# A change to a kernel

A Trainium2 kernel in raw Bass. Each change is traced through the code before it is run; then its result is given, and at the end why.

## The inputs

From the reference program:

~~~python
D_MODEL = 1024
BATCH = 1
SEQ = 128
DEPTH = 1
DEC_BATCH = 1
DEC_SEQ = 1024
PAST_LEN = 256
GRID_W = 64
A_HEADS = 4
A_HEAD_DIM = 64
A_WIDTH = A_HEADS * A_HEAD_DIM
CHUNK = 128
POOL_WINDOWS = (2, 4, 8, 16)
POOL_GROUP = 64
B_WIDTH = len(POOL_WINDOWS) * POOL_GROUP
C_HEADS = 8
QK_NOPE = 64
QK_ROPE = 32
V_DIM = 64
Q_LORA = 384
KV_LORA = 256
C_WIDTH = C_HEADS * V_DIM
MIX_WIDTH = A_WIDTH + B_WIDTH + C_WIDTH
ROPE_AXIS = QK_ROPE // 2
ROPE_THETA = 10000.0
Q_BLOCK = 128
ATTN_SCALE = (QK_NOPE + QK_ROPE) ** -0.5
OFF_U = 0
OFF_V = OFF_U + A_WIDTH
OFF_P = OFF_V + A_WIDTH
OFF_CQ = OFF_P + B_WIDTH
OFF_CKV = OFF_CQ + Q_LORA
OFF_KR = OFF_CKV + KV_LORA
PROJ_COLS = OFF_KR + QK_ROPE
N_EXPERTS = 16
EXPERT_FF = 1024
EC_CAPACITY = 2
NORM_EPS = 1e-6
kernel_name = "hybrid_diffusion_ec_mla_step"
_drawn_inputs = setup_inputs
def setup_inputs(seed: int = 0) -> dict:
    key = jax.random.key(seed)
    ks = jax.random.split(key, 26)
    f32 = jnp.float32
    def nrm(k, shape, scale):
        return jax.random.normal(k, shape, f32) * scale
    return {
        "x_prompt": nrm(ks[0], (BATCH, SEQ, D_MODEL), 1.0),
        "x_sample": nrm(ks[1], (DEC_BATCH, DEC_SEQ, D_MODEL), 1.0),
        "cache_ckv": nrm(ks[2], (DEC_BATCH, DEPTH, PAST_LEN, KV_LORA), 1.0),
        "cache_krope": nrm(ks[3], (DEC_BATCH, DEPTH, PAST_LEN, QK_ROPE), 1.0),
        "c": nrm(ks[4], (DEC_BATCH, D_MODEL), 1.0),
        "c_ctx": nrm(ks[5], (D_MODEL,), 1.0),
        "w_ada": nrm(ks[6], (DEPTH, D_MODEL, 6 * D_MODEL), 0.5 * D_MODEL ** -0.5),
        "b_ada": nrm(ks[7], (DEPTH, 6 * D_MODEL), 0.01),
        "norm1_g": 1.0 + nrm(ks[8], (DEPTH, D_MODEL), 0.05),
        "norm2_g": 1.0 + nrm(ks[9], (DEPTH, D_MODEL), 0.05),
        "w_in": nrm(ks[10], (DEPTH, D_MODEL, PROJ_COLS), D_MODEL ** -0.5),
        "w_s": nrm(ks[11], (DEPTH, A_HEADS, CHUNK, CHUNK), CHUNK ** -0.5),
        "b_s": 1.0 + nrm(ks[12], (DEPTH, A_HEADS, CHUNK), 0.1),
        "w_pool": nrm(ks[13], (DEPTH, len(POOL_WINDOWS), POOL_GROUP, POOL_GROUP), POOL_GROUP ** -0.5),
        "pool_scale": 1.0 + nrm(ks[14], (DEPTH, B_WIDTH), 0.1),
        "q_norm_g": 1.0 + nrm(ks[15], (DEPTH, Q_LORA), 0.05),
        "w_qb": nrm(ks[16], (DEPTH, Q_LORA, C_HEADS * (QK_NOPE + QK_ROPE)), Q_LORA ** -0.5),
        "kv_norm_g": 1.0 + nrm(ks[17], (DEPTH, KV_LORA), 0.05),
        "w_kvb": nrm(ks[18], (DEPTH, KV_LORA, C_HEADS * (QK_NOPE + V_DIM)), KV_LORA ** -0.5),
        "w_out": nrm(ks[19], (DEPTH, MIX_WIDTH, D_MODEL), MIX_WIDTH ** -0.5),
        "w_router": nrm(ks[20], (DEPTH, D_MODEL, N_EXPERTS), D_MODEL ** -0.5),
        "w_e1": nrm(ks[21], (DEPTH, N_EXPERTS, D_MODEL, EXPERT_FF), D_MODEL ** -0.5),
        "w_e3": nrm(ks[22], (DEPTH, N_EXPERTS, D_MODEL, EXPERT_FF), D_MODEL ** -0.5),
        "w_e2": nrm(ks[23], (DEPTH, N_EXPERTS, EXPERT_FF, D_MODEL), EXPERT_FF ** -0.5),
        "final_norm_g": 1.0 + nrm(ks[24], (D_MODEL,), 0.05),
    }
def setup_inputs(seed=0):
    import zlib
    import numpy as np
    out = dict(_drawn_inputs(seed))
    spreads = {}
    factors = {'cache_ckv': 8.0,
     'cache_krope': 8.0,
     'b_ada': 4.416,
     'norm2_g': 5.258,
     'b_s': 4.629,
     'pool_scale': 4.017,
     'q_norm_g': 8.0}
    for name, (base, spread) in spreads.items():
        noise = np.random.default_rng([zlib.crc32(name.encode()), seed]).standard_normal(out[name].shape)
        drawn = base * np.exp(spread * noise) if base else spread * noise
        out[name] = __import__('jax').numpy.asarray(drawn.astype(out[name].dtype))
    for name, factor in factors.items():
        out[name] = (out[name] * factor).astype(out[name].dtype)
    return out
~~~

## The kernel

This version passes the check below. Parts that the changes do not touch are left out, as marked.

~~~python
from contextlib import ExitStack
import numpy as np
import concourse.bass as bass
from concourse import mybir
ALU = mybir.AluOpType
ACT = mybir.ActivationFunctionType
F32 = mybir.dt.float32
U32 = mybir.dt.uint32
AX_X = mybir.AxisListType.X
P = 128
D = 1024
KD = D // P
NS, NPR = 1024, 128
T = NS + NPR
NT = T // P
# ... lines 16 to 20 left out
HEADS, NOPE, ROPE, VD = 8, 64, 32, 64
# ... lines 22 to 25 left out
NE, FF = 16, 1024
# ... lines 27 to 30 left out
EPS = 1e-6
# ... lines 32 to 36 left out
PICKED = T + 1124
V_N1, V_N2, V_C, V_PS, V_QN, V_KN, V_ROWS = 0, 8, 16, 32, 34, 37, 39
def tables():
    eye_ones = np.concatenate([np.eye(P), np.ones((P, P))], 1).astype(np.float32)
    inv = np.zeros((P, 2, FLAT), np.float32)
    for g, w in enumerate((2, 4, 8, 16)):
# ... lines 43 to 47 left out
    axis = ROPE // 2
    freq = (1.0 / (10000.0 ** (np.arange(0, axis, 2, dtype=np.float32) / axis))).astype(np.float32)
# ... lines 50 to 53 left out
    for r in range(ROPE):
        ang = pos[r // axis] * freq[r % 8]
        cos[r, :NS] = np.cos(ang)
        sin[r, :NS] = np.sin(ang) * (-1.0 if r % axis < 8 else 1.0)
# ... lines 58 to 66 left out
def plan_jobs():
    jobs = [("vecs", "D"), ("w_s", "D")]
    jobs += [("h", g, k, "DA"[k % 2]) for g in range(3) for k in range(KD)]
    jobs += [("ada", 0, "D"), ("mod", 0, "D")]
    jobs += [("va", t, "A") for t in range(NT)]
    jobs += [("u", 0, g, "A") for g in range(3)]
    jobs += [("ada", 1, "D"), ("u", 1, 0, "A"), ("mod", 1, "D")] + [("g1", c, hf, "D") for c in range(2) for hf in range(2)]
    jobs += [("u", 1, g, "A") for g in (1, 2)]
    pin = [("pin", m, g, "D") for m in range(2) for g in range(3)]
    jobs += [("ada", 2, "D"), pin[0], ("mod", 2, "D")] + pin[1:]
    latent = [("ckv", m, g, "D") for g in range(3) for m in range(2)]
    latent += [("cq", m, g, "D") for g in range(3) for m in range(3)] + [("kr", 0, "D")]
    gates = [("gate", m, g, "D") for m in range(2) for g in range(3)]
    for n, job in enumerate(latent):
        jobs.append(job)
        if n and latent[n - 1][:2] in (("ckv", 1), ("cq", 2)):
            jobs.append(("sskv" if latent[n - 1][0] == "ckv" else "ssq", latent[n - 1][2], "D"))
        if job[0] == "cq" and gates:
            jobs.append(gates.pop(0))
    jobs += [("kr", g, "D") for g in (1, 2)]
    jobs += [("pool", m, g, "A") for m in range(2) for g in range(3)]
    jobs += [("cache_c", "D"), ("cache_r", "D"), ("new", "D")]
    return jobs
def build(nc, x_prompt, x_sample, cache_ckv, cache_krope, c, c_ctx, w_ada, b_ada, norm1_g, norm2_g,
          w_in, w_s, b_s, w_pool, pool_scale, q_norm_g, w_qb, kv_norm_g, w_kvb, w_out, w_router,
          w_e1, w_e3, w_e2, final_norm_g, eye_ones, inv_count, q_rope, k_rope, flip_count,
          y_prompt, y_sample, new_ckv, new_krope):
    JOBS = plan_jobs()
    NUM = {j[:-1]: n for n, j in enumerate(JOBS)}
    OUT = [sum(j[-1] == JOBS[n][-1] for j in JOBS[:n + 1]) for n in range(len(JOBS))]
    ctx = ExitStack()
    with ctx:
        def sb(name, shape, dt=F32):
            return ctx.enter_context(nc.sbuf_tensor(name, shape, dt))
        def sem(name):
            return ctx.enter_context(nc.semaphore(name))
        ps = ctx.enter_context(nc.psum_tensor("ps", [P, 8, 512], F32))
        bank = [ps[:, b, :] for b in range(8)]
        wreg = sb("wreg", [P, 24576])
# ... lines 106 to 108 left out
        def view(region, at, *dims):
            n = int(np.prod(dims))
            v = region[:, at:at + n]
            if len(dims) == 2:
                return v.rearrange("p (a b) -> p a b", a=dims[0])
            if len(dims) == 3:
                return v.rearrange("p (a b c) -> p a b c", a=dims[0], b=dims[1])
            return v
        w_in_sb = view(wreg, 0, KD, COLS)
        ada_ring = [view(wreg, 11520 + s * 2048, 2048) for s in range(RING)]
        pin = view(wreg, 11520, 2, FLAT)
        win_sum = [view(wreg, 13888 + s * FLAT, FLAT) for s in range(4)]
        cqT = view(wreg, 18624, 3, T)
        q_mul = view(wreg, 22080, T)
        kr_mul = view(wreg, 23232, T)
        qT = view(wreg, 0, 2, T)
        kT = view(wreg, 2304, 2, ALLK)
        v_sb = view(wreg, 5120, 11, P)
        new_out = view(wreg, 6528, KVL + NOPE)
        cache_c = view(wreg, 6848, 2, KVL)
        cache_r = view(wreg, 7360, 2, P)
        w_out_sb = view(wreg, 8192, KD, D)
        x_again = [view(wreg, 16384 + s * D, D) for s in range(2)]
        x2 = [view(wreg, 18432 + s * D, D) for s in range(2)]
        x2n = [view(wreg, 20480 + s * D, D) for s in range(2)]
# ... lines 134 to 140 stand in the diff
        wq_raw = view(hreg, 7680, 3, 2 * QK)
        wq = view(hreg, 8256, 3, 2, P)
        h2T = hT
        y_rows = [view(hreg, s * D, D) for s in range(2)]
        x2_p = view(hreg, 2048, D)
        pick_p = view(hreg, 3072, PSLOTS)
        pick_gate = view(hreg, 3328, PSLOTS)
        pick_gate_T = view(hreg, 3584, 2, P)
        diag_idx = view(hreg, 3840, PSLOTS)
        final_row = view(hreg, 4096, D)
        ypT = view(hreg, YPT, KD, PSLOTS)
        y_p = [view(hreg, 7168 + s * D, D) for s in range(2)]
        diag_gate = view(hreg, 7168, PSLOTS)
        x_sb = view(mreg, 0, NT, D)
# ... lines 155 to 158 left out
        x_rows = [view(mreg, s * D, D) for s in range(2)]
# ... lines 160 to 164 left out
        fin_squares = [view(mreg, s * D, D) for s in range(2)]
# ... lines 166 to 177 left out
        picked = view(creg, PICKED, NE)
# ... lines 179 to 188 left out
        g1_rows = sb("g1_rows", [P, 2, D])
# ... lines 190 to 201 left out
        pick_s = sb("pick_s", [P, NE], U32)
        idx_g = [sb(f"idx_g{s}", [P, 1], U32) for s in range(2)]
        idx_s = sb("idx_s", [P, 1], U32)
        ss_x, rs_x, rx = stat[:, 0:9], stat[:, 9:18], stat[:, 18:27]
        a_max, a_neg, a_sum, a_rec = (stat[:, 28 + 4 * s:32 + 4 * s] for s in range(4))
        ss2, rs2 = stat[:, 44:46], stat[:, 46:48]
        x2_dram = nc.dram_tensor("x2_rows", [NS, D], F32, kind="Internal").ap()
        xn_dram = nc.dram_tensor("xn_rows", [NS, D], F32, kind="Internal").ap()
        def tok_rows(sample, prompt, t):
            return sample[0, t * P:(t + 1) * P, :] if t < NT - 1 else prompt[0]
# ... lines 212 to 244 left out
            "flip_in", "list_ok", "flip_mm", "turned_ok", "merged", "picks_mm", "picks_ok", "r_step"))
        diag_ok, row_mm, onehot_ok, xp_mm, xp_ok, turn_mm, pgt_ok, x2p_in = (sem(s) for s in (
            "diag_ok", "row_mm", "onehot_ok", "xp_mm", "xp_ok", "turn_mm", "pgt_ok", "x2p_in"))
        xp_put, yp_mm, yp_out, prompt_mm, prompt_ok = (sem(s) for s in (
            "xp_put", "yp_mm", "yp_out", "prompt_mm", "prompt_ok"))
        w1_in = [sem(f"w1_in{s}") for s in range(2)]
        w3_in = [sem(f"w3_in{s}") for s in range(2)]
        w2_in = [sem(f"w2_in{s}") for s in range(2)]
        idx_ok, sidx_ok = sem("idx_ok"), sem("sidx_ok")
        rows_in = [sem(f"rows_in{s}") for s in range(2)]
        h_mm, silu_ok, hid_ok, y_mm, y_out, tr_mm, tr_out = (sem(s) for s in (
# ... lines 256 to 265 stand in the diff
            if JOBS[n][0] == "ada":
                eng.wait_ge(ada_mm, (JOBS[n][1] + 1) * KD)
            else:
                eng.wait_ge(job_mm, sum(j[0] != "ada" for j in JOBS[:n + 1]))
        block = ctx.enter_context(nc.Block())
        @block.sync
        def _(sp):
            sp.dma_start(const[:], eye_ones).then_inc(const_in, 16)
            for row, src, n in ((V_N1, norm1_g[0], 8), (V_N2, norm2_g[0], 8), (V_C, c[0], 8), (V_C + 8, c_ctx, 8),
                                (V_PS, pool_scale[0], 2), (V_QN, q_norm_g[0], 3), (V_KN, kv_norm_g[0], 2)):
                sp.dma_start(vecs[row:row + n, :], src.rearrange("(n p) -> n p", p=P)).then_inc(vecs_in, 16)
            sp.dma_start(ws_raw, w_s[0].rearrange("h p q -> p h q")).then_inc(ws_in, 16)
            for t in range(NT):
                sp.dma_start(x_sb[:, t, :], tok_rows(x_sample, x_prompt, t)).then_inc(x_in[t], 16)
# ... lines 280 to 293 left out
            for s, (a, z) in enumerate(((OFF_V, OFF_P), (0, OFF_V), (OFF_P, COLS))):
# ... lines 295 to 331 left out
            for t in range(2):
                sp.dma_start(x_again[t], tok_rows(x_sample, x_prompt, t)).then_inc(xa_in[t], 16)
# ... lines 334 to 347 left out
            for t in range(NT):
                s = t % 2
                sp.wait_ge(x2_ok, t + 1)
                if t < NT - 1:
                    sp.dma_start(x2_dram[t * P:(t + 1) * P, :], x2[s]).then_inc(x2_st[s], 16)
                if t + 2 < NT:
                    sp.dma_start(x_again[s], tok_rows(x_sample, x_prompt, t + 2)).then_inc(xa_in[s], 16)
# ... lines 355 to 362 left out
            sp.dma_start(x2_p, x2[0]).then_inc(x2p_in, 16)
            sp.dma_start(final_row, final_norm_g.rearrange("(a d) -> a d", a=1).to_broadcast([P, D])).then_inc(frow_in, 16)
# ... lines 365 to 370 left out
                sp.dma_start(w2[s], w_e2[0, 0, s * 512:(s + 1) * 512, :].rearrange(
                    "(k p) f -> p k f", p=P)).then_inc(w2_in[s], 16)
            with sp.Fori(0, NE - 1) as e:
                for s in range(2):
                    sp.wait_ge(h_mm, e * 16 + 8 * s + 8)
                    sp.dma_start(w1[s], w_e1[0, bass.ds(e + 1, 1), :, s * 512:(s + 1) * 512].rearrange(
                        "e (k p) f -> p (e k) f", p=P)).then_inc(w1_in[s], 16)
                    sp.dma_start(w3[s], w_e3[0, bass.ds(e + 1, 1), :, s * 512:(s + 1) * 512].rearrange(
                        "e (k p) f -> p (e k) f", p=P)).then_inc(w3_in[s], 16)
                sp.wait_ge(y_mm, e * 8 + 8)
# ... lines 381 to 393 stand in the diff
                g0, gn = GROUPS[g]
                for k in range(KD):
                    mm = pe.matmul(bank[n % 8][:, 0:gn], w_in_sb[:, k, w_at + m * P:w_at + (m + 1) * P],
                                   hT[:, k, g0:g0 + gn], start=(k == 0), stop=(k == KD - 1))
                return mm
            def ada_part(r, ks):
                o = bank[NUM[("ada", r)] % 8]
                pe.wait_ge(cond_ok, 1)
                for k in ks:
                    ch = r * KD + k
# ... lines 404 to 409 left out
            for n, job in enumerate(JOBS):
# ... lines 411 to 422 left out
                elif kind == "w_s":
# ... lines 424 to 426 left out
                elif kind == "ada":
                    ada_part(job[1], range(4 if job[1] else 0, KD))
                elif kind == "mod":
# ... lines 430 to 432 left out
                elif kind == "g1":
# ... lines 434 to 437 left out
                elif kind == "h":
# ... lines 439 to 441 left out
                    for a, t in enumerate(GTILES[g]):
                        mm = pe.transpose(o[:, a * P:(a + 1) * P], x_sb[:, t, k * P:(k + 1) * P], ident)
                elif kind == "va":
# ... lines 445 to 453 left out
                elif kind == "u":
                    pe.wait_ge(w_in_in[1], 16)
                    mm = project(n, 0, job[1], job[2])
                elif kind == "pin":
                    pe.wait_ge(w_in_in[2], 16)
                    mm = project(n, OFF_P, job[1], job[2])
                elif kind == "ckv":
                    mm = project(n, OFF_CKV, job[1], job[2])
                elif kind == "cq":
                    mm = project(n, OFF_CQ, job[1], job[2])
                elif kind in ("sskv", "ssq"):
# ... lines 465 to 474 left out
                elif kind == "kr":
# ... lines 476 to 482 left out
                elif kind == "gate":
# ... lines 484 to 487 left out
                    for a, t in enumerate(GTILES[g]):
# ... lines 489 to 492 left out
                elif kind == "pool":
# ... lines 494 to 499 left out
                elif kind == "cache_c":
# ... lines 501 to 505 left out
                elif kind == "cache_r":
                    for s in range(2):
                        mm = pe.transpose(o[:, s * P:(s + 1) * P], cache_r[:, s, :], ident)
                elif kind == "new":
# ... lines 510 to 516 left out
            last = len(JOBS) - 1
            for n in range(last - 7, last + 1):
# ... lines 519 to 556 left out
            def keys_values(i):
                pe.wait_ge(wkv_in, i * 64 + 64)
                for g, (k0, kn) in enumerate(K_GROUPS):
# ... lines 560 to 570 left out
            def attend(i, fill):
# ... lines 572 to 580 left out
                def weigh(t, half):
                    if t < NT - 1:
                        pe.wait_ge(t_out, i * 50 + turns_before(2 * t + 1, 1 + half) + 1)
                        tiles = range(5 * half, 5 * half + 5)
# ... lines 585 to 587 left out
                    if t > 0 and half == 0:
# ... lines 589 to 623 left out
            def out_proj(x, ks=range(KD)):
                t, hf = divmod(x, 2)
                if ks[0] == 0:
# ... lines 627 to 633 left out
                    elif x >= 4:
                        pe.wait_ge(o_out, x - 3)
                    elif x >= 2:
# ... lines 637 to 645 left out
            with pe.Fori(0, 3) as i:
# ... lines 647 to 674 left out
            def by_expert(g):
# ... lines 676 to 678 left out
                for a, t in enumerate(R_TILES[g]):
                    mm = pe.transpose(bank[(0, 0, 3)[g]][0:NE, a * P:(a + 1) * P], prob_e[:, t, :], ident)
                mm.then_inc(back_mm, 1)
            for t in range(2, 8):
# ... lines 683 to 691 left out
                elif t == 5:
# ... lines 693 to 715 left out
            for a, x in enumerate((diag_idx, diag_gate)):
# ... lines 717 to 726 left out
            for half in range(2):
                mm = pe.transpose(bank[5][:, half * P:(half + 1) * P], pick_gate[:, half * P:(half + 1) * P], ident)
# ... lines 729 to 731 left out
            for a, x in enumerate((list_val, list_idx_f)):
# ... lines 733 to 743 left out
            def gathered(half, b, k, q, first=False):
                if k == 0:
                    pe.wait_ge(rows_in[b], half * 16 + 16)
                if not (first and k < 2):
                    pe.wait_ge(tr_out, q - 1)
                o = bank[6 + k % 2]
                pe.transpose(o[:, 0:CAPS], x_rows[b][:, k * P:(k + 1) * P], ident).then_inc(tr_mm, 1)
            def back(e, k, q):
                if k == 0:
                    pe.wait_ge(y_out, e * 8 + 8)
                pe.wait_ge(tr_out, q - 1)
                o = bank[6 + k % 2]
                pe.transpose(o[:, 0:P], yT[:, k, :], ident).then_inc(tr_mm, 1)
            def expert(half, b, first=False, final=False):
                e = half * 2 + b
                pe.wait_ge(xp_put, e + 1)
                for f in range(8):
                    s = f // 4
                    if f % 4 == 0:
                        pe.wait_ge(w1_in[s], e * 16 + 16)
                        pe.wait_ge(w3_in[s], e * 16 + 16)
                    for w, o, freed in ((w1, bank[f % 2], silu_ok), (w3, bank[2 + f % 2], hid_ok)):
                        if not (first and f < 2):
                            pe.wait_ge(freed, e * 8 + f - 1)
                        for k in range(KD):
                            if f == 0 and w is w1 and k in (0, KD - 1):
                                pe.wait_ge(tr_out, e * 16 + (8 if first else 0) - (k == 0))
# ... lines 771 to 778 stand in the diff
                    if not (first and dm < 2):
                        pe.wait_ge(y_out, e * 8 + dm - 1)
                    for f in range(8):
                        if dm == 0 and f % 4 == 0:
                            pe.wait_ge(w2_in[f // 4], e * 16 + 16)
                        if dm == 0 and f in (0, 7):
                            pe.wait_ge(hid_ok, e * 8 + 7 + f // 7)
                        mm = pe.matmul(bank[4 + dm % 2][:, 0:CAP], w2[f // 4][:, f % 4, dm * P:(dm + 1) * P],
                                       hidT[:, f, :], start=(f == 0), stop=(f == 7))
                    mm.then_inc(y_mm, 1)
# ... lines 789 to 791 left out
            for k in range(KD):
                gathered(0, 0, k, k, first=True)
            expert(0, 0, first=True)
            with pe.Fori(0, NE // 2 - 1) as i2:
                expert(i2, 1)
                expert(i2 + 1, 0)
            expert(NE // 2 - 1, 1, final=True)
            for k in range(KD):
                back(NE - 1, k, NE * 16 - 8 + k)
            for half in range(2):
                for k in range(KD):
                    mm = pe.transpose(bank[2 * half + k // 4][:, k % 4 * P:(k % 4 + 1) * P],
                                      ypT[:, k, half * P:(half + 1) * P], ident)
                mm.then_inc(yp_mm, 1)
            for half in range(2):
                pe.wait_ge(yp_out, half + 1)
                for hf in range(2):
                    mm = pe.matmul(bank[4 + hf], pick_gate_T[:, half, :], y_p[half][:, hf * 512:(hf + 1) * 512],
                                   start=(half == 0), stop=(half == 1))
            mm.then_inc(prompt_mm, 1)
        @block.scalar
        def _(act):
# ... lines 814 to 818 left out
            for t in range(NT):
                act.wait_ge(x_in[t], 16)
                a = act.activation(hreg[:, t * D:(t + 1) * D], x_sb[:, t, :], ACT.Square, accum_out=ss_x[:, t:t + 1])
# ... lines 822 to 824 left out
            act.activation(rs_x, rs_x, ACT.Sqrt).then_inc(sqrt_ok, 1)
            squares = 0
            for n, job in enumerate(JOBS):
                kind = job[0]
                o = bank[n % 8]
                if kind in ("ckv", "cq"):
# ... lines 831 to 840 left out
                    act.activation(sq[:, squares % 4, 0:gn], src[:, job[1], at:at + gn], ACT.Square).then_inc(sq_ok, 1)
                    squares += 1
                if kind in ("sskv", "ssq"):
# ... lines 844 to 846 left out
                    act.activation(rt[:, m % 2, 0:gn], rt[:, m % 2, 0:gn], ACT.Sqrt).then_inc(nsqrt_ok, 1)
# ... lines 848 to 855 left out
                elif kind == "va":
                    if job[1] == 0:
                        act.wait_ge(gain_ok, 1)
                        evicted(act, NUM[("h", 2, KD - 1)])
                        for g, (x, w) in enumerate(GROUPS):
# ... lines 861 to 866 left out
                elif kind == "u":
                    g0, gn = GROUPS[job[2]]
                    a = act.activation(mixT[:, job[1], g0:g0 + gn], o[:, 0:gn], ACT.Gelu_apprx_tanh)
                elif kind == "pool":
# ... lines 871 to 874 left out
            def keys_out(i):
                for g, (k0, kn) in enumerate(K_GROUPS):
# ... lines 877 to 880 left out
            def attend(i):
# ... lines 882 to 887 left out
                for n in range(18):
# ... lines 889 to 897 left out
                    src = ps[:, s:s + 3, :].rearrange("p b f -> p (b f)")[:, 0:w]
                    act.activation(prob[n % 2][:, 0:w], src, ACT.Exp, bias=a_neg[:, n % 4:n % 4 + 1], scale=SCALE,
                                   accum_out=a_sum[:, n % 4:n % 4 + 1]).then_inc(exp_ok, 1)
# ... lines 901 to 905 left out
            with act.Fori(0, 3) as i:
# ... lines 907 to 924 left out
            for t in range(NT):
# ... lines 926 to 936 left out
                act.activation(x2n[s], x2[s], ACT.Square, accum_out=ss2[:, s:s + 1]).then_inc(ss2_ok, 1)
                act.wait_ge(var2_ok, t + 1)
                act.activation(rs2[:, s:s + 1], ss2[:, s:s + 1], ACT.Sqrt).then_inc(sqrt2_ok, 1)
                act.wait_ge(rec2_ok, t + 1)
                act.activation(x2n[s], x2[s], ACT.Copy, scale=rs2[:, s:s + 1]).then_inc(x2n_ok, 1)
            h2_evict(8)
            router_exp(2)
            for k in range(KD):
                act.wait_ge(xp_mm, k // 2 + 1)
                ins = act.activation(xpT[:, k, :], bank[XP_BANK[k // 2]][:, k % 2 * PSLOTS:(k % 2 + 1) * PSLOTS],
                                     ACT.Identity, bias=modT[:, 1, 24 + k:25 + k], scale=gain2[:, 1, k:k + 1])
# ... lines 948 to 954 stand in the diff
                        act.wait_ge(hid_ok, e * 8 + f - 1)
                    act.activation(silu_h[:, f % 2, :], bank[f % 2][:, 0:CAP], ACT.Silu).then_inc(silu_ok, 1)
                for dm in range(8):
                    act.wait_ge(y_mm, e * 8 + dm + 1)
                    act.activation(yT[:, dm, :], bank[4 + dm % 2][:, 0:CAPS], ACT.Copy,
                                   scale=modT[:, 0, 40 + dm:41 + dm])
# ... lines 961 to 986 stand in the diff
            def then(ins):
                steps[0] += 1
                ins.then_inc(dve_step, 1)
                dve.wait_ge(dve_step, steps[0])
            dve.memset(cond[:], 0.0)
            dve.memset(w_pool_sb[:], 0.0)
            dve.memset(b_rows, 0.0).then_inc(cleared, 1)
            def fold_wq(i):
                dve.wait_ge(wq_in, i * 16 + 16)
                for k in range(3):
                    g = vT[:, V_QN + k:V_QN + k + 1]
                    raw = wq_raw[:, k, :].rearrange("p (j f) -> p j f", j=2)
                    dve.tensor_scalar(wq[:, k, :, 0:QK], raw, g, None, ALU.mult)
                    src = raw[:, :, NOPE:QK].rearrange("p j (b s e) -> p j b s e", b=2, s=2)
                    dst = wq[:, k, :, QK:P].rearrange("p j (b s e) -> p j b s e", b=2, s=2)
                    for s in range(2):
                        ins = dve.tensor_scalar(dst[:, :, :, s, :], src[:, :, :, 1 - s, :], g, None, ALU.mult)
                ins.then_inc(wq_ok, 1)
            normed = 0
            for n, job in enumerate(JOBS):
                kind = job[0]
                o = bank[n % 8]
                if job[-1] != "D":
# ... lines 1010 to 1015 left out
                elif kind == "w_s":
                    dve.tensor_copy(wsT[:].rearrange("p h q -> p (h q)"), o).then_inc(out_d, 1)
                    dve.wait_ge(ssx_ok, 3)
                    dve.tensor_scalar(rs_x, ss_x, 1.0 / D, EPS, ALU.mult, ALU.add).then_inc(var_ok, 1)
                    dve.wait_ge(sqrt_ok, 1)
                    dve.reciprocal(rx, rs_x).then_inc(rx_ok, 1)
                    dve.wait_ge(rx_ok, 1)
                    for t in range(NT):
                        dve.tensor_scalar(x_sb[:, t, :], x_sb[:, t, :], rx[:, t:t + 1], None,
                                          ALU.mult).then_inc(xn_ok, 1)
                elif kind == "ada":
# ... lines 1027 to 1029 left out
                    dve.tensor_tensor(mod_rows, o, b_rows[:, r, :], ALU.add).then_inc(out_d, 1)
                elif kind == "mod":
# ... lines 1032 to 1037 left out
                    if r in (0, 2):
                        evicted(dve, n)
                        gain, at, vn = (gain1, 8, V_N1) if r == 0 else (gain2, 32, V_N2)
                        for cnd in range(2):
                            ins = dve.scalar_tensor_tensor(out=gain[:, cnd, :], in0=modT[:, cnd, at:at + 8], scalar=1.0,
                                                           in1=vT[:, vn:vn + 8], op0=ALU.add, op1=ALU.mult)
                        ins.then_inc(gain_ok, 1)
                    if r == 0:
                        dve.wait_ge(gain_ok, 1)
                        evicted(dve, NUM[("h", 2, KD - 2)])
                        for g, (x, w) in enumerate(GROUPS):
                            for k in range(0, KD, 2):
                                ins = dve.tensor_scalar(hT[:, k, x:x + w], hT[:, k, x:x + w],
                                                        gain1[:, g // 2, k:k + 1], modT[:, g // 2, k:k + 1],
                                                        ALU.mult, ALU.add)
                            ins.then_inc(mod_h_d, 1)
                elif kind == "g1":
                    dve.tensor_copy(g1_rows[:, job[1], job[2] * 512:job[2] * 512 + 512], o).then_inc(out_d, 1)
                elif kind == "h":
# ... lines 1057 to 1059 left out
                elif kind == "pin":
# ... lines 1061 to 1071 left out
                elif kind == "ckv":
# ... lines 1073 to 1075 left out
                elif kind == "cq":
                    g0, gn = GROUPS[job[2]]
                    dve.tensor_copy(cqT[:, job[1], g0:g0 + gn], o[:, 0:gn]).then_inc(out_d, 1)
                elif kind in ("sskv", "ssq"):
# ... lines 1080 to 1082 left out
                    evicted(dve, max(x for x in range(n) if JOBS[x][-1] == "D"))
                    r = rt[:, normed % 2, 0:gn]
                    dve.tensor_scalar(r, o[:, 0:gn], 1.0 / width, EPS, ALU.mult, ALU.add).then_inc(nvar_ok, 1)
                    dve.wait_ge(nvar_ok, normed + 1)
                    dve.wait_ge(nsqrt_ok, normed + 1)
                    then(dve.reciprocal(r, r))
                    normed += 1
                    if kind == "sskv":
                        at = g0 if g < 2 else KEYS
                        for m in range(2):
                            ins = dve.scalar_tensor_tensor(out=ckvT[:, m, at:at + gn], in0=ckvT[:, m, at:at + gn],
                                                           scalar=vT[:, V_KN + m:V_KN + m + 1], in1=r,
                                                           op0=ALU.mult, op1=ALU.mult)
                        ins.then_inc(out_d, 1)
                    else:
                        dve.wait_ge(rope_in, 32)
                        dve.tensor_tensor(q_mul[:, g0:g0 + gn], q_mul[:, g0:g0 + gn], r, ALU.mult).then_inc(out_d, 1)
                elif kind == "kr":
# ... lines 1101 to 1107 left out
                    dve.tensor_tensor(tmp, o[0:64, 0:gn], kr_mul[0:64, g0:g0 + gn], ALU.mult)
                    then(dve.tensor_tensor(main, o[64:128, 0:gn], kr_mul[64:128, g0:g0 + gn], ALU.mult))
                    dve.tensor_tensor(kT[64:128, 0, at:at + gn], tmp, main, ALU.add)
                    dve.tensor_tensor(kT[64:128, 1, at:at + gn], tmp, main, ALU.add).then_inc(out_d, 1)
                elif kind == "gate":
# ... lines 1113 to 1117 left out
                    evicted(dve, max(x for x in range(n) if JOBS[x][-1] == "D"))
                    a = gn // P
                    tmp = share[:, 0:gn]
                    then(dve.tensor_tensor(tmp.rearrange("p (a q) -> p a q", a=a),
                                           o[:, 0:gn].rearrange("p (a q) -> p a q", a=a),
                                           bs_sb[:, m:m + 1, :].to_broadcast([P, a, P]), ALU.add))
                    dve.tensor_tensor(mixT[:, m, g0:g0 + gn], mixT[:, m, g0:g0 + gn], tmp, ALU.mult).then_inc(out_d, 1)
                elif kind == "cache_c":
                    dve.tensor_copy(ckvT[:, :, NS:KEYS], o.rearrange("p (k s) -> p k s", k=2)).then_inc(out_d, 1)
                elif kind == "cache_r":
                    dve.tensor_copy(kT[64:128, 0, NS:KEYS], o[64:128, 0:PAST])
                    dve.tensor_copy(kT[64:128, 1, NS:KEYS], o[64:128, 0:PAST]).then_inc(out_d, 1)
                elif kind == "new":
                    dve.tensor_copy(new_out, o[:, 0:KVL + NOPE]).then_inc(out_d, 1)
            evicted(dve, max(n for n in range(len(JOBS)) if JOBS[n][-1] == "D"))
            def queries_out(i, x):
# ... lines 1134 to 1136 left out
                dve.tensor_tensor(qT[:, j, g0:g0 + gn], bank[Q_BANK[x]][:, 0:gn], q_mul[:, g0:g0 + gn],
                                  ALU.mult).then_inc(q_out, 1)
# ... lines 1139 to 1143 left out
            def highest(i, n):
# ... lines 1145 to 1147 left out
                src = ps[:, s:s + 3, :].rearrange("p b f -> p (b f)")[:, 0:w]
# ... lines 1149 to 1151 left out
                dve.tensor_scalar(a_neg[:, r:r + 1], a_max[:, r:r + 1], -SCALE, None, ALU.mult).then_inc(neg_ok, 1)
# ... lines 1153 to 1157 left out
            def attend(i, more):
                def weighed(t):
                    dve.wait_ge(pv_mm, i * NT + t + 1)
                    dve.tensor_copy(mreg[:, bass.ds(i * T + 4 * T + t * P, P)], bank[7][:, 0:P]).then_inc(pv_out, 1)
                for n in range(18):
# ... lines 1163 to 1169 left out
                    dve.reciprocal(a_rec[:, r:r + 1], a_sum[:, r:r + 1]).then_inc(rec_ok, 1)
                    dve.wait_ge(rec_ok, i * 18 + n + 1)
                    dve.tensor_scalar(prob[n % 2][:, 0:w], prob[n % 2][:, 0:w], a_rec[:, r:r + 1], None,
                                      ALU.mult).then_inc(norm_ok, 1)
# ... lines 1174 to 1183 left out
            with dve.Fori(0, 3) as i:
# ... lines 1185 to 1187 left out
            def o_evict(x):
# ... lines 1189 to 1194 left out
                dve.tensor_tensor(x2[s][:, hf * 512:(hf + 1) * 512], bank[o_bank(x)],
                                  g1_rows[:, t // 8, hf * 512:(hf + 1) * 512], ALU.mult).then_inc(o_out, 1)
            def norm2(t):
                s = t % 2
                dve.wait_ge(ss2_ok, t + 1)
                dve.tensor_scalar(ss2[:, s:s + 1], ss2[:, s:s + 1], 1.0 / D, EPS, ALU.mult, ALU.add).then_inc(var2_ok, 1)
                dve.wait_ge(sqrt2_ok, t + 1)
                dve.reciprocal(rs2[:, s:s + 1], rs2[:, s:s + 1]).then_inc(rec2_ok, 1)
# ... lines 1203 to 1218 left out
            def normalised(g):
                a, z = R_TILES[g][0], R_TILES[g][-1] + 1
                dve.wait_ge(r_exp, g + 1)
                routed(dve.tensor_reduce(r_stat[:, 1, a:z], prob_e[:, a:z, :], AX_X, ALU.add))
                routed(dve.reciprocal(r_stat[:, 2, a:z], r_stat[:, 1, a:z]))
                dve.tensor_tensor(prob_e[:, a:z, :], prob_e[:, a:z, :],
                                  r_stat[:, 2, a:z].unsqueeze(2).to_broadcast([P, z - a, NE]),
                                  ALU.mult).then_inc(prob_ok, 1)
# ... lines 1227 to 1244 left out
            def prompt_diagonals():
                routed(dve.tensor_copy(top_idx_f[0:NE, CAPS:CAP], list_idx[:, 2 * CAPS:CAPS + CAP]))
                for out, src in ((diag_idx, top_idx_f), (diag_gate, top_val)):
                    ins = dve.tensor_tensor(out[0:NE, :].rearrange("p (e s) -> p e s", e=NE),
                                            src[0:NE, CAPS:CAP].unsqueeze(1).to_broadcast([NE, NE, CAPP]),
                                            ident[0:NE, 0:NE].unsqueeze(2).to_broadcast([NE, NE, CAPP]), ALU.mult)
                ins.then_inc(diag_ok, 1)
            def prompt_picks():
                dve.wait_ge(row_mm, 1)
                routed(dve.tensor_scalar(pick_p, bank[5][:, 0:PSLOTS], flip_sb[:, P:P + 1], None, ALU.is_equal))
                dve.tensor_tensor(pick_gate, pick_p, bank[5][:, PSLOTS:2 * PSLOTS], ALU.mult).then_inc(onehot_ok, 1)
# ... lines 1256 to 1317 left out
            routed(dve.tensor_scalar(last_i, last_i, float(R_TILES[1][0] * P), None, ALU.add))
# ... lines 1319 to 1321 left out
            mask, diff = merge_mask[0:NE, :], merge_diff[0:NE, :]
            dve.tensor_tensor(mask, first_v, last_v, ALU.is_ge)
            dve.tensor_tensor(top_val[0:NE, 0:CAPS], first_v, last_v, ALU.max)
            routed(dve.tensor_tensor(diff, first_i, last_i, ALU.subtract))
            routed(dve.tensor_tensor(diff, diff, mask, ALU.mult))
            dve.tensor_tensor(top_idx_f[0:NE, 0:CAPS], diff, last_i, ALU.add).then_inc(merged, 1)
            dve.wait_ge(picks_mm, 1)
            dve.tensor_copy(picked, bank[4][:, 0:NE])
            dve.tensor_copy(pick_s[:], bank[4][:, NE:2 * NE]).then_inc(picks_ok, 1)
            def gathered(b, k, q):
# ... lines 1332 to 1342 stand in the diff
                for f in range(8):
                    dve.wait_ge(silu_ok, e * 8 + f + 1)
# ... lines 1345 to 1352 stand in the diff
            for k in range(KD):
                gathered(0, k, k)
            expert(0, 0, first=True)
            expert(1, 1, unscattered=True)
            expert(2, 0, unscattered=True)
            with dve.Fori(1, NE // 2 - 1) as i2:
# ... lines 1359 to 1383 stand in the diff
            def then(ins):
                steps[0] += 1
                ins.then_inc(pool_step, 1)
                pool.wait_ge(pool_step, steps[0])
            pool.wait_ge(ada_mm, 24)
            pool.memset(pin, 0.0).then_inc(pool_cleared, 1)
            pool.wait_ge(inv_in, 16)
            for m in range(2):
                evicted(pool, NUM[("pin", m, 2)])
                p, a, b = pin[:, m, :], win_sum[2 * m], win_sum[2 * m + 1]
                then(pool.memset(b[:, 0:FLAT], 0.0))
                then(pool.memset(a[:, 0:FLAT], 0.0))
                then(pool.tensor_tensor(a[:, 1:FLAT], p[:, 1:FLAT], p[:, 0:FLAT - 1], ALU.add))
                lo = 64 if m == 0 else 0
                then(pool.tensor_tensor(b[lo:, 2:FLAT - 1], a[lo:, 1:FLAT - 2], a[lo:, 3:FLAT], ALU.add))
                if m == 1:
                    then(pool.tensor_tensor(a[:, 4:FLAT - 4], b[:, 2:FLAT - 6], b[:, 6:FLAT - 2], ALU.add))
                    then(pool.tensor_tensor(b[64:, 8:FLAT - 8], a[64:, 4:FLAT - 12], a[64:, 12:FLAT - 4], ALU.add))
                then(pool.tensor_tensor(a[0:64, :], a[0:64, :], inv_sb[0:64, m, :], ALU.mult))
                then(pool.tensor_tensor(a[64:, :], b[64:, :], inv_sb[64:, m, :], ALU.mult))
# ... lines 1404 to 1406 left out
            for t in range(NT):
                pool.wait_ge(o_out, 2 * t + 2)
                pool.wait_ge(xa_in[t % 2], 16 * (t // 2 + 1))
                pool.tensor_tensor(x2[t % 2], x2[t % 2], x_again[t % 2], ALU.add).then_inc(x2_ok, 1)
            def gather(e, b, later=True):
                if later:
                    pool.wait_ge(h_mm, (e - 2) * 16 + 1)
                pool.tensor_copy(idx_g[b][:], pick_s[:, e:e + 1]).then_inc(idx_ok, 1)
                pool.wait_ge(idx_ok, e + 1)
                pool.indirect_dma_start(out=x_rows[b], out_offset=None, in_=xn_dram,
                                        in_offset=bass.IndirectOffsetOnAxis(ap=idx_g[b][:], axis=0)
# ... lines 1418 to 1420 left out
            def scatter(e, b, ready):
                pool.tensor_copy(idx_s[:], pick_s[:, e:e + 1]).then_inc(sidx_ok, 1)
                pool.wait_ge(sidx_ok, e + 1)
                pool.wait_ge(tr_out, ready)
                pool.indirect_dma_start(out=x2_dram, out_offset=bass.IndirectOffsetOnAxis(ap=idx_s[:], axis=0),
                                        in_=y_rows[b], in_offset=None, compute_op=ALU.add).then_inc(added, 16)
                if e + 2 < NE:
                    put_prompt(e + 2)
                pool.wait_ge(added, (e + 1) * 16)
            pool.wait_ge(picks_ok, 1)
            for s in range(2):
                pool.wait_ge(xn_st[s], 16 * 4)
                pool.wait_ge(x2_st[s], 16 * 4)
            gather(0, 0, later=False)
            gather(1, 1, later=False)
# ... lines 1436 to 1445 stand in the diff
CHUNK_TILES = (4, 4, 2)
def o_bank(x):
    return (1, 2, 0, 3)[x] if x < 4 else 1 + x % 2
# ... lines 1449 to 1455 stand in the diff
        'w_e1', 'w_e3', 'w_e2', 'final_norm_g']
_OUTS = [(1, NPR, D), (1, NS, D), (1, 1, NPR, KVL), (1, 1, NPR, ROPE)]
def kernel(**inputs):
    import concourse.bacc as _bacc
    from concourse.bass_utils import run_bass_kernel_spmd as _run
    nc = _bacc.Bacc("TRN2", target_bir_lowering=False, num_devices=1)
    arrays, args = {}, []
    for name, a in [(n, inputs[n]) for n in _INS] + list(tables().items()):
        a = np.ascontiguousarray(a)
        arrays[f"in_{name}_dram"] = a
        args.append(nc.dram_tensor(f"in_{name}_dram", a.shape, mybir.dt.from_np(a.dtype), kind="ExternalInput").ap())
    for i, shape in enumerate(_OUTS):
# ... lines 1468 to 1470 left out
    return tuple(r.results[0][f"out_{i}_dram"] for i in range(len(_OUTS)))
~~~

## The check

Each version is built for the chip and then run in the instruction-level simulator with its race detector on. The run must end, and the outputs must be finite and agree with the reference within bounds. A version can fail by a data race, a semaphore race, a deadlock, NaN or inf, wrong values, a read of memory that it has not written, or a refusal by the build. The simulator fills memory that was never written with NaN and refuses most reads of bytes that still belong to an earlier tile.

## Change 1, to the kernel above

~~~diff
--- before.py
+++ after.py
@@ -134,7 +134,8 @@
         w1 = [view(wreg, s * 4096, KD, 512) for s in range(2)]
         w3 = [view(wreg, 8192 + s * 4096, KD, 512) for s in range(2)]
         w2 = [view(wreg, 16384 + s * 4096, 4, D) for s in range(2)]
-        x_fin = [view(wreg, t * D, D) for t in range(NT)]
+        x_fin = [view(wreg, (0, 8192)[t // 4] + t % 4 * D, D) for t in range(8)]
+        p_fin = view(wreg, 12288, D)
         hT = view(hreg, 0, KD, T)
         prob = [view(hreg, s * KEYS, KEYS) for s in range(2)]
         probT = view(hreg, 2 * KEYS, 4, KEYS)
@@ -256,10 +257,12 @@
             "h_mm", "silu_ok", "hid_ok", "y_mm", "y_out", "tr_mm", "tr_out"))
         added = sem("added")
         fin_in = [sem(f"fin_in{t}") for t in range(NT - 1)]
-        fin_st = sem("fin_st")
-        frow_in = sem("frow_in")
+        fin_st, frow_in, late_in, late_st, p_st = (sem(s) for s in ("fin_st", "frow_in", "late_in", "late_st", "p_st"))
         fss_ok, fvar_ok, fsqrt_ok, frec_ok, fin_ok = (sem(s) for s in (
             "fss_ok", "fvar_ok", "fsqrt_ok", "frec_ok", "fin_ok"))
+        fin_sets = [(x_fin[t], ss_x[:, t:t + 1], rs_x[:, t:t + 1]) for t in range(8)]
+        fin_sets += [(y_rows[1], ss2[:, 0:1], rs2[:, 0:1]), (p_fin, ss2[:, 1:2], rs2[:, 1:2])]
+        LATE, PROMPT = 8, 9
         def evicted(eng, n):
             eng.wait_ge(out_d if JOBS[n][-1] == "D" else out_a, OUT[n])
         def computed(eng, n):
@@ -381,13 +384,18 @@
                 for s in range(2):
                     sp.dma_start(w2[s], w_e2[0, bass.ds(e + 1, 1), s * 512:(s + 1) * 512, :].rearrange(
                         "e (k p) f -> p (e k) f", p=P)).then_inc(w2_in[s], 16)
-            sp.wait_ge(added, 16 * NE)
+            sp.wait_ge(h_mm, 16 * (NE - 1) + 8)
+            sp.wait_ge(added, 16 * (NE - 1))
             for t in range(NT - 1):
                 sp.dma_start(x_fin[t], x2_dram[t * P:(t + 1) * P, :]).then_inc(fin_in[t], 16)
-            for n, t in enumerate(FIN_ORDER):
-                sp.wait_ge(fin_ok, n + 1)
-                sp.dma_start(tok_rows(y_sample, y_prompt, t), x_fin[t]).then_inc(fin_st, 16)
-            sp.wait_ge(fin_st, 16 * NT)
+            for t in range(NT - 1):
+                sp.wait_ge(fin_ok, t + 1)
+                sp.dma_start(y_sample[0, t * P:(t + 1) * P, :], x_fin[t]).then_inc(fin_st, 16)
+            sp.wait_ge(fin_ok, PROMPT + 1)
+            sp.dma_start(y_prompt[0], p_fin).then_inc(p_st, 16)
+            sp.wait_ge(fin_st, 16 * (NT - 1))
+            sp.wait_ge(p_st, 16)
+            sp.wait_ge(late_st, 16)
         @block.tensor
         def _(pe):
             def project(n, w_at, m, g):
@@ -771,8 +779,8 @@
                             mm = pe.matmul(o[:, 0:CAP], w[s][:, k, (f % 4) * P:(f % 4 + 1) * P], xsT[b][:, k, :],
                                            start=(k == 0), stop=(k == KD - 1))
                         mm.then_inc(h_mm, 1)
-                    if not first:
-                        back(e - 1, f, e * 16 + f)
+                    for k in (() if first else (2 * f, 2 * f + 1) if final and f < 4 else () if final else (f,)):
+                        back(e - 1, k, e * 16 + k)
                 for dm in range(8):
                     if not final:
                         gathered(half + b, 1 - b, dm, e * 16 + 8 + dm)
@@ -948,7 +956,22 @@
             ins.then_inc(xp_ok, 1)
             act.wait_ge(turn_mm, 1)
             act.activation(pick_gate_T, bank[5][:, 0:2 * P].rearrange("p (h t) -> p h t", h=2), ACT.Copy).then_inc(pgt_ok, 1)
-            def expert(e, first=False):
+            def fin_square(n):
+                rows, ss, _ = fin_sets[n]
+                if n < LATE:
+                    act.wait_ge(fin_in[n], 16)
+                elif n == LATE:
+                    act.wait_ge(tr_out, NE * 16)
+                else:
+                    act.wait_ge(prompt_ok, 1)
+                if n >= 2:
+                    act.wait_ge(fss_ok, n - 1)
+                act.activation(fin_squares[n % 2], rows, ACT.Square, accum_out=ss).then_inc(fss_ok, 1)
+            def fin_sqrt(n):
+                rs = fin_sets[n][2]
+                act.wait_ge(fvar_ok, n + 1)
+                act.activation(rs, rs, ACT.Sqrt).then_inc(fsqrt_ok, 1)
+            def expert(e, first=False, final=False):
                 for f in range(8):
                     act.wait_ge(h_mm, e * 16 + 2 * f + 1)
                     if not (first and f < 2):
@@ -961,26 +984,24 @@
                     act.activation(hreg[:, bass.ds(e * CAPP + YPT + dm * PSLOTS, CAPP)],
                                    bank[4 + dm % 2][:, CAPS:CAP], ACT.Copy,
                                    scale=modT[:, 1, 40 + dm:41 + dm]).then_inc(y_out, 1)
+                    if final:
+                        fin_square(dm)
+                        if dm > 0:
+                            fin_sqrt(dm - 1)
             expert(0, first=True)
-            with act.Fori(1, NE) as e:
+            with act.Fori(1, NE - 1) as e:
                 expert(e)
+            expert(NE - 1, final=True)
+            fin_sqrt(7)
             for half in range(2):
                 act.wait_ge(yp_mm, half + 1)
                 act.activation(y_p[half], ps[:, 2 * half:2 * half + 2, :].rearrange("p b f -> p (b f)"),
                                ACT.Copy).then_inc(yp_out, 1)
-            for n in range(NT + 1):
-                if n < NT:
-                    t = FIN_ORDER[n]
-                    if t == NT - 1:
-                        act.wait_ge(prompt_ok, 1)
-                    else:
-                        act.wait_ge(fin_in[t], 16)
-                    if n >= 2:
-                        act.wait_ge(fss_ok, n - 1)
-                    act.activation(fin_squares[n % 2], x_fin[t], ACT.Square, accum_out=ss_x[:, n:n + 1]).then_inc(fss_ok, 1)
-                if n > 0:
-                    act.wait_ge(fvar_ok, n)
-                    act.activation(rs_x[:, n - 1:n], rs_x[:, n - 1:n], ACT.Sqrt).then_inc(fsqrt_ok, 1)
+                if half == 0:
+                    fin_square(LATE)
+            fin_sqrt(LATE)
+            fin_square(PROMPT)
+            fin_sqrt(PROMPT)
         @block.vector
         def _(dve):
             steps = [0]
@@ -1332,11 +1353,18 @@
                 dve.wait_ge(tr_mm, q + 1)
                 dve.tensor_scalar(xsT[b][:, k, 0:CAPS], bank[6 + k % 2][:, 0:CAPS], gain2[:, 0, k:k + 1],
                                   modT[:, 0, 24 + k:25 + k], ALU.mult, ALU.add).then_inc(tr_out, 1)
-            def back(e, b, k, q, first=False):
+            def back(e, b, k, q, first=False, last=False):
                 if k == 0 and not first:
                     dve.wait_ge(added, (e - 1) * 16)
                 dve.wait_ge(tr_mm, q + 1)
                 o = bank[6 + k % 2]
+                if last:
+                    if k == 0:
+                        dve.wait_ge(late_in, 16)
+                    dve.scalar_tensor_tensor(out=y_rows[b][:, k * P:(k + 1) * P], in0=o[:, 0:P],
+                                             scalar=picked[:, e:e + 1], in1=y_rows[1 - b][:, k * P:(k + 1) * P],
+                                             op0=ALU.mult, op1=ALU.add).then_inc(tr_out, 1)
+                    return
                 dve.tensor_scalar(y_rows[b][:, k * P:(k + 1) * P], o[:, 0:P],
                                   creg[:, bass.ds(PICKED + e, 1)], None, ALU.mult).then_inc(tr_out, 1)
             def expert(e, b, first=False, unscattered=False, final=False):
@@ -1345,8 +1373,8 @@
                     dve.wait_ge(h_mm, e * 16 + 2 * f + 2)
                     dve.tensor_tensor(hidT[:, f, :], bank[2 + f % 2][:, 0:CAP], silu_h[:, f % 2, :],
                                       ALU.mult).then_inc(hid_ok, 1)
-                    if not first:
-                        back(e - 1, 1 - b, f, e * 16 + f, first=unscattered)
+                    for k in (() if first else (2 * f, 2 * f + 1) if final and f < 4 else () if final else (f,)):
+                        back(e - 1, 1 - b, k, e * 16 + k, first=unscattered)
                 for dm in range(8):
                     if not final:
                         gathered(1 - b, dm, e * 16 + 8 + dm)
@@ -1359,25 +1387,34 @@
                 expert(i2 * 2 + 1, 1)
                 expert(i2 * 2 + 2, 0)
             expert(NE - 1, 1, final=True)
+            def fin_var(n):
+                _, ss, rs = fin_sets[n]
+                dve.wait_ge(fss_ok, n + 1)
+                dve.tensor_scalar(rs, ss, 1.0 / D, EPS, ALU.mult, ALU.add).then_inc(fvar_ok, 1)
+            def fin_scale(n):
+                rows, ss, rs = fin_sets[n]
+                dve.wait_ge(fsqrt_ok, n + 1)
+                dve.reciprocal(ss, rs).then_inc(frec_ok, 1)
+                dve.wait_ge(frec_ok, n + 1)
+                dve.scalar_tensor_tensor(out=rows, in0=rows, scalar=ss, in1=final_row,
+                                         op0=ALU.mult, op1=ALU.mult).then_inc(fin_ok, 1)
+            def fin_norm(n):
+                fin_var(n)
+                fin_scale(n)
+            dve.wait_ge(frow_in, 16)
+            for t in range(NT - 1):
+                fin_var(t)
+                if t > 0:
+                    fin_scale(t - 1)
+            fin_scale(7)
             for k in range(KD):
-                back(NE - 1, 1, k, NE * 16 - 8 + k)
-            dve.wait_ge(frow_in, 16)
+                back(NE - 1, 1, k, NE * 16 - 8 + k, last=True)
+            fin_norm(LATE)
             dve.wait_ge(prompt_mm, 1)
             dve.wait_ge(x2p_in, 16)
-            dve.tensor_tensor(x_fin[NT - 1], x2_p, ps[:, 4:6, :].rearrange("p b f -> p (b f)"),
+            dve.tensor_tensor(p_fin, x2_p, ps[:, 4:6, :].rearrange("p b f -> p (b f)"),
                               ALU.add).then_inc(prompt_ok, 1)
-            for n in range(NT + 1):
-                if n < NT:
-                    dve.wait_ge(fss_ok, n + 1)
-                    dve.tensor_scalar(rs_x[:, n:n + 1], ss_x[:, n:n + 1], 1.0 / D, EPS, ALU.mult,
-                                      ALU.add).then_inc(fvar_ok, 1)
-                if n > 0:
-                    t = FIN_ORDER[n - 1]
-                    dve.wait_ge(fsqrt_ok, n)
-                    dve.reciprocal(rx[:, n - 1:n], rs_x[:, n - 1:n]).then_inc(frec_ok, 1)
-                    dve.wait_ge(frec_ok, n)
-                    dve.scalar_tensor_tensor(out=x_fin[t], in0=x_fin[t], scalar=rx[:, n - 1:n], in1=final_row,
-                                             op0=ALU.mult, op1=ALU.mult).then_inc(fin_ok, 1)
+            fin_norm(PROMPT)
         @block.gpsimd
         def _(pool):
             steps = [0]
@@ -1436,10 +1473,18 @@
             pool.wait_ge(xp_ok, 1)
             put_prompt(0)
             put_prompt(1)
-            for e in range(NE):
+            for e in range(NE - 1):
                 if e + 2 < NE:
                     gather(e + 2, e % 2)
-                scatter(e, e % 2, min(e * 16 + 24, NE * 16))
+                scatter(e, e % 2, e * 16 + 24)
+            pool.tensor_copy(idx_s[:], pick_s[:, NE - 1:NE]).then_inc(sidx_ok, 1)
+            pool.wait_ge(sidx_ok, NE)
+            pool.indirect_dma_start(out=y_rows[0], out_offset=None, in_=x2_dram,
+                                    in_offset=bass.IndirectOffsetOnAxis(ap=idx_s[:], axis=0)).then_inc(late_in, 16)
+            pool.wait_ge(fin_st, 16 * (NT - 1))
+            pool.wait_ge(fin_ok, LATE + 1)
+            pool.indirect_dma_start(out=y_sample[0], out_offset=bass.IndirectOffsetOnAxis(ap=idx_s[:], axis=0),
+                                    in_=y_rows[1], in_offset=None).then_inc(late_st, 16)
 Q_BANK = (1, 2, 4, 5, 0, 3)
 K_GROUPS = ((0, 512), (512, 512), (1024, 384))
 V_BANK, V_TILES = (5, 3, 4), (4, 4, 3)
@@ -1449,7 +1494,6 @@
 def turns_before(n, ch):
     return 3 * n + ch if n < 16 else 32 + n
 XP_BANK = (1, 2, 6, 7)
-FIN_ORDER = (NT - 1,) + tuple(range(NT - 1))
 LAST_SQ = {2 * g + 1: ("sskv", g) for g in range(3)} | {6 + 3 * g + 2: ("ssq", g) for g in range(3)}
 _INS = ['x_prompt', 'x_sample', 'cache_ckv', 'cache_krope', 'c', 'c_ctx', 'w_ada', 'b_ada', 'norm1_g', 'norm2_g',
         'w_in', 'w_s', 'b_s', 'w_pool', 'pool_scale', 'q_norm_g', 'w_qb', 'kv_norm_g', 'w_kvb', 'w_out', 'w_router',
~~~

### Trace

1. Hunks in order.
 - `x_fin`: eight tiles at wreg 0..4095 and 8192..12287; new `p_fin` at 12288..13311.
 - Semaphores `late_in`, `late_st`, `p_st` added; `fin_sets` maps n=0..9 to rows, ss and rs (`ss_x`/`rs_x`, then `ss2`/`rs2`; n=8 is `y_rows[1]`, n=9 is `p_fin`).
 - SP: loads start at `h_mm` 248 and `added` 240; stores reordered.
 - PE: last expert does two `back` transposes per f for f<4.
 - ACT: squares and roots move into expert 15's dm loop; the Fori ends at 14.
 - DVE: `back` gains a `last` form that adds `y_rows[0]`; final norm split.
 - Pool: scatter 15 becomes a gather from `x2_dram` and a plain scatter to `y_sample`.
 - `FIN_ORDER` removed.

2. Could x_fin loads overwrite live weights? w1[0] is wreg 0..4095, w1[1] 4096..8191, w3[0] 8192..12287, w3[1] 12288..16383. x_fin[0..3] fill w1[0]; x_fin[4..7] fill w3[0]. PE increments `h_mm` twice per f, so expert 15 reaches 240+8=248 after f=3, with `s = f // 4` still 0 through f=3. `sp.wait_ge(h_mm, 16 * (NE - 1) + 8)` is exactly that, and the Trainium skill's TensorE page states that matmuls complete in program order. p_fin lies in w3[1]; DVE writes it after `prompt_mm`, which PE raises after all of its weight reads.

3. Are x2_dram loads early? Scatters 0..14 give `added` 15*16=240, which SP awaits; scatter 15 into x2_dram is gone, so no write follows. The pool's late gather also comes after scatter(14)'s `pool.wait_ge(added, (e + 1) * 16)` = 240. Both only read.

4. tr counts under the doubled backs. Before expert 15, tr_out is 8+8+14*16=240. PE at f=0 issues k=0,1 (q=240,241), f=1 k=2,3, f=3 k=6,7 (q=247). DVE issues the same k after the same f's hid product. For k=1 PE waits tr_out 240, for k=7 246: the drain of k-2 in the same bank 6+k%2 is covered, and the latest drain needed is from an earlier f. No trip waits on itself. scatter(14) needs 14*16+24=248, reached after f=3. `y_out` for `back(14, 0)` is 120, all of expert 14.

5. Can ACT's new waits lock PE? ACT at dm raises `y_out`, then waits `fin_in[dm]`. That load needs `h_mm` 248 and `added` 240, hence tr_out 248, all from the f loop, which ends before any y matmul. At dm=1 ACT does square(1) then `fin_sqrt(0)`, waiting `fvar_ok` 1. DVE leaves expert 15 after f=7 (final has no gathers), then fin_var(0) on `fss_ok` 1. fin_var(1) needs `fss_ok` 2, which ACT raises before sqrt(0); fin_scale(0) needs `fsqrt_ok` 1. Middle trip t=4: var on fss 5, scale(3) on fsqrt 4, and ACT at dm=4 emits square(4) then sqrt(3) on fvar 4. Last: ACT sqrt(6) at dm=7, then `fin_sqrt(7)` on fvar 8, DVE scale(7) on fsqrt 8. The chains advance.

6. The tail. DVE then does `back(15, 1, k, 248 + k, last=True)`. PE's back needs y_out 128, already raised, and tr_out 247..254. DVE waits `late_in`, which pool produces without needing anything later from DVE. ACT half 0 needs `yp_mm` 1, after the eight transposes; then square(8) on tr_out 256, and half 1 gives `yp_out` 2. DVE fin_var(8) waits fss 9; ACT sqrt(8) follows yp_out. PE's `prompt_mm` needs yp_out 2, so p_fin, `prompt_ok`, square(9), sqrt(9) follow. fin_ok ends at 10, matching SP's PROMPT+1. Pool waits fin_st 128 and fin_ok 9, both independent of its final scatter. No cycle appears.

7. y_rows. Slot 1: DVE's k=0 still passes `dve.wait_ge(added, (e - 1) * 16)` = 224, so scatter(13) has read it. Slot 0: the late gather writes after `added` 240, when scatter(14)'s read is done, and after tr_out 248 covers DVE's writes. `idx_s` is rewritten after the same 240; `sidx_ok` reaches 16=NE. DVE reads slot 0 after the full 16 of `late_in`. ACT reads slot 1 at tr_out 256; the in-place scale follows fsqrt 9, hence ACT's square. The final scatter waits fin_ok 9.

8. Are fin_squares safe so early? They occupy mreg 0..2047, the same floats as `x_rows`. x_rows[1]'s last reader is PE's `gathered` in expert 14's dm loop, and x_rows[0]'s is one expert earlier. ACT has waited expert 15's h_mm, issued after those transposes. Buffers live in expert 15 coexisted with x_rows through expert 14, so a hidden mreg view cannot share those floats without already clashing. Between squares, n waits fss n-1: n=8 waits 7, which is square 6 finished in the same slot.

9. Statistics. For n<8 the ss and rs columns are distinct; n=8,9 use the two ss2 columns. `reciprocal(ss, rs)` follows fsqrt, and the scalar read follows `frec_ok` n+1, so the stale same-engine scalar in the Trainium skill's VectorE page is fenced.

10. Operands and values. The `last` instruction has one PSUM input (bank 6 or 7) and one SBUF input starting at partition 0, inside the one-PSUM-input limit; `picked` column 15 is fp32 and was written before `picks_ok`. Row values are x2 plus experts 0..14 plus gate times expert 15, then normalised, which equals the full sum. y_sample first receives rows lacking expert 15; the 128 picked rows are replaced only after fin_st reaches 8*16=128. One expert's picks are distinct tokens, so no destination repeats. Other rows are complete already. The pick lines are partly left out but unchanged.

11. PSUM at the end: yp transposes use banks 0..3, whose silu and hid reads precede DVE's tr_out values that PE awaits; prompt matmuls use banks 4 and 5, whose ACT reads precede y_out 128.

12. Weighing: no race, cycle or missing term remains. The riskiest new access is the load of x2 rows over w1[0]/w3[0] during expert 15, closed by `sp.wait_ge(h_mm, 16 * (NE - 1) + 8)`; the second is the y_sample scatter, closed by `pool.wait_ge(fin_st, 16 * (NT - 1))`. The total of semaphores cannot be formed from the printed lines, and three more is small growth. The forecast is that it passes.

Verdict before the run: it passes the check (chance of passing: 88 in 100).

### Result

The version passed the check.

## Why change 1 passed

A near version deadlocked:

~~~text
DeadlockException: Deadlock detected!
simulate(): machine quiescent with 50 timeline(s) still parked — deadlock:
  core 0 I-304: parked on SemWait { wait: SyncWait { sync_type: semaphore, id: 252, ant_name: Some("fin_ok"), wait_mode: sem_ge_imm, wait_value: Some(10), wait_reg: None }, receive_overhead_ns: 0 }
  core 0 I-4013: parked on SemWait { wait: SyncWait { sync_type: semaphore, id: 232, ant_name: Some("tr_out"), wait_mode: sem_ge_imm, wait_value: Some(249), wait_reg: None }, receive_overhead_ns: 29 }
~~~

From that version to this one:

~~~diff
--- before.py
+++ after.py
@@ -258,6 +258,5 @@
         added = sem("added")
         fin_in = [sem(f"fin_in{t}") for t in range(NT - 1)]
-        fin_st, frow_in, late_in, late_ok, late_st, p_st = (sem(s) for s in (
-            "fin_st", "frow_in", "late_in", "late_ok", "late_st", "p_st"))
+        fin_st, frow_in, late_in, late_st, p_st = (sem(s) for s in ("fin_st", "frow_in", "late_in", "late_st", "p_st"))
         fss_ok, fvar_ok, fsqrt_ok, frec_ok, fin_ok = (sem(s) for s in (
             "fss_ok", "fvar_ok", "fsqrt_ok", "frec_ok", "fin_ok"))
@@ -963,5 +962,5 @@
                     act.wait_ge(fin_in[n], 16)
                 elif n == LATE:
-                    act.wait_ge(late_ok, KD)
+                    act.wait_ge(tr_out, NE * 16)
                 else:
                     act.wait_ge(prompt_ok, 1)
@@ -1365,5 +1364,5 @@
                     dve.scalar_tensor_tensor(out=y_rows[b][:, k * P:(k + 1) * P], in0=o[:, 0:P],
                                              scalar=picked[:, e:e + 1], in1=y_rows[1 - b][:, k * P:(k + 1) * P],
-                                             op0=ALU.mult, op1=ALU.add).then_inc(late_ok, 1)
+                                             op0=ALU.mult, op1=ALU.add).then_inc(tr_out, 1)
                     return
                 dve.tensor_scalar(y_rows[b][:, k * P:(k + 1) * P], o[:, 0:P],
~~~

The change reroutes the last expert's rows. They no longer go to `x2_dram` through a scatter-add; DVE adds them to the rows gathered in `y_rows[0]` and writes the sums to `y_rows[1]`. That new form of `back` still has to serve the old count: PE waits `pe.wait_ge(tr_out, q - 1)` before each transpose into `bank[6 + k % 2]`.

For the closing loop q runs 248 to 255, so the waits run 247 to 254. `tr_out` stands at 248 after expert 15's eight doubled `back` calls, so k=0 and k=1 pass. For k=2 PE needs 249, which only the `last` instruction can supply. Here it ends in `op0=ALU.mult, op1=ALU.add).then_inc(tr_out, 1)`, so the count climbs to 256, and ACT's `act.wait_ge(tr_out, NE * 16)` is met.

The near version incremented `late_ok` in that place and ACT awaited `late_ok` at `KD`. `tr_out` therefore stayed at 248. Its message shows an instruction parked on `tr_out` for 249, likely PE's k=2 transpose. With no further transposes, the late and prompt tiles never finish, so another instruction, likely SP's wait for `PROMPT + 1`, stays parked on `fin_ok` at 10. The rule, a wait needs an increment on its own semaphore, comes from the code and the message.

The trace in hindsight. The forecast was right. Step 6 decided it: it gives PE's closing waits as `tr_out` 247..254 and ACT's as 256, the chain that the near version broke. It does not itself quote the `then_inc(tr_out, 1)` that feeds them. Recounted: 8+8+14*16=240, then 248 after the doubled backs, then 256; `added` 240; `fin_st` 128; `fin_ok` 10. Step 8 argued around left-out views of mreg, and step 10 around left-out pick lines; step 12 could not total the semaphores. The pass settles these for the simulator and build, not for the chip.

To carry over. When a change gives an instruction a new form or a new semaphore, check every wait that counted the old increment, here the producer's bank-reuse wait as well as the final consumer's, up to its last value.
